# A change to a kernel

A Trainium2 kernel in raw Bass. Each change is traced through the code before it is run; then its result is given, and at the end why.

## The inputs

From the reference program:

~~~python
D_MODEL = 1024
BATCH = 1
SEQ = 1024
DEPTH = 1
PLE_DIM = 256
BRANCH_WIDTH = D_MODEL // 2
HEAD_DIM = 128
RET_HEADS = BRANCH_WIDTH // HEAD_DIM
GDN_HEADS = BRANCH_WIDTH // HEAD_DIM
LRU_WIDTH = BRANCH_WIDTH
LRU_BLOCKS = 8
LRU_C = 8.0
CONV_WIDTH = 4
CHUNK = 64
N_BRANCHES = 3
ROPE_BASE = 10000.0
N_EXPERTS = 64
TOP_K = 8
N_GROUPS = 8
TOPK_GROUPS = 4
EXPERT_FF = 256
SHARED_FF = 256
ROUTED_SCALE = 2.5
MOE_BLOCK = 256
LN_EPS = 1e-5
DN_ALPHA = (2 * DEPTH) ** 0.25
DN_BETA = (8 * DEPTH) ** -0.25
IN_SPLITS = (BRANCH_WIDTH, BRANCH_WIDTH, BRANCH_WIDTH, BRANCH_WIDTH,
             3 * BRANCH_WIDTH, BRANCH_WIDTH, GDN_HEADS, GDN_HEADS,
             LRU_WIDTH, LRU_WIDTH,
             N_BRANCHES * D_MODEL)
D_IN = sum(IN_SPLITS)
kernel_name = 'hybrid_ret_gdn_rglru_moe_deepnorm'
~~~

The reference program's inputs, by name, type and shape:

~~~text
x: float32 [1, 1024, 1024]
p: float32 [1, 1, 1024, 256]
ln_in_g: float32 [1024]
ln_in_b: float32 [1024]
w_in: float32 [1, 1024, 8200]
b_in: float32 [1, 8200]
ret_norm_g: float32 [1, 512]
ret_norm_b: float32 [1, 512]
gdn_conv_w: float32 [1, 4, 1536]
gdn_a_log: float32 [1, 4]
gdn_dt_bias: float32 [1, 4]
gdn_norm_g: float32 [1, 128]
lru_conv_w: float32 [1, 4, 512]
lru_conv_b: float32 [1, 512]
lru_w_r: float32 [1, 8, 64, 64]
lru_b_r: float32 [1, 512]
lru_w_i: float32 [1, 8, 64, 64]
lru_b_i: float32 [1, 512]
lru_lambda: float32 [1, 512]
w_branch: float32 [1, 3, 512, 1024]
w_out: float32 [1, 1024, 1024]
ln1_g: float32 [1, 1024]
ln1_b: float32 [1, 1024]
router_w: float32 [1, 1024, 64]
router_b: float32 [1, 64]
exp_w_gu: float32 [1, 64, 1024, 512]
exp_w_down: float32 [1, 64, 256, 1024]
sh_w_gu: float32 [1, 1024, 512]
sh_w_down: float32 [1, 256, 1024]
ple_w_e: float32 [1, 256, 1024]
ple_w_g: float32 [1, 1024, 1024]
ple_b_g: float32 [1, 1024]
ln2_g: float32 [1, 1024]
ln2_b: float32 [1, 1024]
~~~

## The kernel

This version passes the check below. Parts that the changes do not touch are left out, as marked.

~~~python
import math
from contextlib import ExitStack
import numpy as np
import concourse.bass as bass
from concourse import mybir
F32 = mybir.dt.float32
I32 = mybir.dt.int32
ALU = mybir.AluOpType
ACT = mybir.ActivationFunctionType
AX = mybir.AxisListType
P = 128
SEQ = 1024
D = 1024
NT = SEQ // P
KD = D // P
W = 512
H = 4
CH = W // P
HALF = 512
HP = P // 2
NE = 64
FF = 256
# ... lines 23 to 35 left out
ALPHA = 2.0 ** 0.25
# ... lines 37 to 45 left out
COLS = {}
def _col_plan():
    at = 0
# ... lines 49 to 55 left out
CONSTS = {}
def rank_rows(r):
    for last, rows in ((2, 216), (4, 192), (8, 176), (16, 168), (24, 152), (32, 144), (36, 136)):
# ... lines 59 to 61 left out
def place_order():
# ... lines 63 to 65 left out
    at = {r: (i + 0.5) / len(double) for i, r in enumerate(double)}
# ... lines 67 to 71 left out
def _const_plan():
    at = 0
# ... lines 74 to 81 left out
def constant_table():
    out = np.zeros((P, N_CONSTS), np.float32)
    def put(name, a):
        at, n = CONSTS[name]
# ... lines 86 to 114 left out
def chained(eng, sem, start=0):
# ... lines 116 to 121 left out
ARENA = 53000
def build(nc, a, out):
    ctx = ExitStack()
    with ctx:
        stage_sems = []
        def sem(name):
            stage_sems.append(nc.alloc_semaphore(name=name))
            return stage_sems[-1]
        A = ctx.enter_context(nc.sbuf_tensor("arena", [P, ARENA], F32))
        PS = ctx.enter_context(nc.psum_tensor("banks", [P, 8, 512], F32))
# ... lines 132 to 140 left out
        def carve(n, at=None):
            at0 = top[0] if at is None else at
            if at is None:
                top[0] += n
            assert at0 + n <= ARENA, (at0, n)
            return A[:, at0:at0 + n]
        cst = carve(N_CONSTS)
        cols = carve(N_COLS)
        def const(name):
            at, n = CONSTS[name]
            return cst[:, at:at + n]
        def col(name, i, n=1):
            at, _ = COLS[name]
# ... lines 154 to 158 left out
        hT = carve(KD * SEQ).rearrange("p (k s) -> p k s", k=KD)
# ... lines 160 to 165 left out
        o_w = [nc.alloc_semaphore(name=f"o_w{i}") for i in range(2)]
# ... lines 167 to 171 left out
        G_RING = base + 3 * CH * PADS + 2 * NT * W
        G_Y = G_RING + 2 * KD * W
        L_RAW = ARENA - CH * PADS - CH * SEQ
        L_YL = ARENA - CH * SEQ
        O_W = ARENA - KD * D
# ... lines 177 to 181 left out
        wo = [carve(KD * HALF, O_W + j * KD * HALF).rearrange("p (k n) -> p k n", k=KD) for j in range(2)]
        R_GROUPS = (C_RQ, C_RK, C_RV, C_RG, C_LX, C_LG)
        G_GROUPS = (C_QKV, C_QKV + W, C_QKV + 2 * W, C_GG)
        def lay(start, end):
            at = [start]
# ... lines 187 to 198 left out
        def ln_stats(v, link, src, st, mv, t):
            for j in range(2):
                link(nc.vector.bn_stats(st[:, t, j, :], src[:, t, j * HALF:(j + 1) * HALF]))
            return nc.vector.bn_aggr(mv[:, t, :], st[:, t, :, :])
        def ln_apply(link, dst, t, mv, rstd, g_row, b_row):
            link(nc.vector.scalar_tensor_tensor(dst[:, t, :], dst[:, t, :], mv[:, t, 0:1], g_row, ALU.subtract, ALU.mult))
            return nc.vector.scalar_tensor_tensor(dst[:, t, :], dst[:, t, :], rstd[:, t:t + 1], b_row, ALU.mult, ALU.add)
# ... lines 206 to 279 left out
        def ret_tensor(pe):
# ... lines 281 to 287 left out
            def turn_tile(t):
                pe.wait_ge(a_h, t + 1)
                for j in range(2):
                    i = 2 * t + j
                    if i >= 4:
                        pe.wait_ge(a_hT, i - 3)
                    for c in range(4):
                        k = 4 * j + c
                        last = nc.tensor.transpose(PS[:, 4 + i % 4, c * P:(c + 1) * P], h_in[:, t, k * P:(k + 1) * P], ident)
                    last.then_inc(a_tp, 1)
# ... lines 298 to 328 left out
            def tile_in(t):
# ... lines 330 to 343 left out
                for hh in range(H):
                    hs = slice(hh * P, (hh + 1) * P)
# ... lines 346 to 348 left out
            for t in range(NT):
# ... lines 350 to 354 left out
                for hh in range(H):
                    hs = slice(hh * P, (hh + 1) * P)
# ... lines 357 to 364 left out
                for hh in range(H):
                    hs = slice(hh * P, (hh + 1) * P)
# ... lines 367 to 377 left out
                for hh in range(H):
                    hs = slice(hh * P, (hh + 1) * P)
                    last = nc.tensor.transpose(PS[:, 7, hs], on_r[:, hs], ident)
                last.then_inc(r_to, 1)
        def ret_scalar(act):
# ... lines 383 to 387 left out
            for i in range(2 * NT):
                t, j = i // 2, i % 2
                act.wait_ge(a_tp, i + 1)
                nc.scalar.activation(hT[:, 4 * j:4 * j + 4, t * P:(t + 1) * P],
                                     PS[:, 4 + i % 4, :].rearrange("p (c s) -> p c s", c=4), ACT.Copy).then_inc(a_hT, 1)
# ... lines 393 to 410 left out
            def turned(t):
# ... lines 412 to 415 left out
                nc.scalar.activation(qTs, PS[:, 2, :], ACT.Copy).then_inc(r_qT, 1)
                act.wait_ge(r_tk, t + 1)
                nc.scalar.activation(kTs, PS[:, 3, :], ACT.Copy).then_inc(r_kT, 1)
            turned(0)
            for t in range(NT):
# ... lines 421 to 427 left out
                for hh in range(H):
                    hs = slice(hh * P, (hh + 1) * P)
# ... lines 430 to 432 left out
        def ret_vector(v):
# ... lines 434 to 438 left out
            def apply(t):
                v.wait_ge(a_rstd, 2 * t + 3)
                ln_apply(link, h_in, t, mv_in, rstd_in, g_row_in, b_row_in).then_inc(a_h, 1)
# ... lines 442 to 446 left out
            for t in range(NT):
                v.wait_ge(a_x[t // 2], 16)
                ln_stats(v, link, h_in, st_in, mv_in, t).then_inc(a_stat, 1)
# ... lines 450 to 480 left out
            for t in range(NT):
# ... lines 482 to 487 left out
                if t + 1 < NT:
                    v.wait_ge(r_dS, t + 1)
                    for hh in range(H):
                        hs = slice(hh * P, (hh + 1) * P)
# ... lines 492 to 564 left out
        (l_par, l_chain, l_z, l_exp, l_lam, l_xc, l_gate, l_gev, l_mz, l_th, l_a, l_in, l_sq,
         l_y, l_st) = (sem("l_" + n) for n in (
# ... lines 567 to 572 left out
        S = [X[:, i, :] for i in range(2)]
# ... lines 574 to 580 left out
        PAIRS = KD // 2
        UNITS = PAIRS * 3
# ... lines 583 to 602 left out
        (g_par, g_grp, g_job, g_ev, g_chain, g_cv, g_si, g_sqr, g_rows, g_rowsb, g_small, g_nea, g_bae, g_act, g_ssn, g_rn, g_sm, g_cum,
         g_cume, g_exp, g_fac, g_one) = (sem("g_" + n) for n in (
             "par", "grp", "job", "ev", "chain", "cv", "si", "sqr", "rows", "rows_sb", "small", "nea", "bae", "act", "ssn", "rn", "sm",
             "cum", "cume", "exp", "fac", "one"))
        p_bc = [sem(f"p_broadcast{i}") for i in range(3)]
        (p_tk, p_tv, p_fb, p_rt, p_rs, p_rd, p_kq, p_kk, p_kbT, p_em, p_eg, p_Ee, p_k, p_v, p_B, p_at, p_qd, p_X0) = (sem("p_" + n) for n in (
            "tk", "tv", "factor_cols", "rows_turned", "rows_in_sbuf", "rows_out", "kq", "kk", "kbT", "em", "eg", "Ee", "k", "v", "B", "at", "qd", "X0"))
        (i_M, i_P, i_Pc, i_U, i_X, i_T, i_Tc, i_Td) = (sem("i_" + n) for n in ("mask", "P", "Pc", "U", "X", "T", "Tc", "Td"))
        BY_BLOCK = (LEVELS - 2) * NT
        (c_wT, c_wTc, c_vn, c_vnc, c_o, c_dS, c_S, c_sq, c_ss, c_rs, c_on, c_to, c_y) = (sem("c_" + n) for n in (
# ... lines 613 to 850 left out
        def gdn_scalar(act):
            def evacuate(job):
                c, half = job // 2, job % 2
                act.wait_ge(g_job, job + 1)
                hs = slice(half * HALF, (half + 1) * HALF)
# ... lines 856 to 907 left out
            nc.scalar.activation(row_sb, PS[0:2 * NT * H, 3, P:2 * P], ACT.Copy).then_inc(p_rs, 1)
# ... lines 909 to 922 left out
            def turned(i):
                act.wait_ge(i_T, i - BY_BLOCK + 1)
                nc.scalar.activation(Xt[:, i % NT, :], PS[:, i % 2, :], ACT.Copy).then_inc(i_Td, 1)
            for i in range(NT, LEVELS * NT + 2):
                if i < LEVELS * NT:
# ... lines 928 to 932 left out
                    if i < (LEVELS - 1) * NT:
                        nc.scalar.activation(Pm[i % 2], PS[:, 2 + i % 2, :], ACT.Copy).then_inc(i_Pc, 1)
                    else:
                        nc.scalar.activation(Pm[i % 2][HP:P, 0:H * HP], PS[HP:P, 2 + i % 2, 0:H * HP], ACT.Copy).then_inc(i_Pc, 1)
                if BY_BLOCK <= i - 2 < (LEVELS - 1) * NT:
                    turned(i - 2)
            def w_rows(t):
# ... lines 940 to 942 left out
                nc.scalar.activation(nwT[t % 2], PS[:, 2, :], ACT.Copy).then_inc(c_wTc, 1)
            act.wait_ge(p_qd, NT)
            w_rows(0)
            for t in range(NT):
# ... lines 947 to 949 left out
                nc.scalar.activation(vnew[t % 2], PS[:, 3, :], ACT.Copy).then_inc(c_vnc, 1)
# ... lines 951 to 956 left out
        def gdn_vector(v):
# ... lines 958 to 1000 left out
            def conv(c):
# ... lines 1002 to 1007 left out
                dst = ctmp[c % 2]
# ... lines 1009 to 1032 left out
            def row_factors():
# ... lines 1034 to 1036 left out
                nc.vector.tensor_tensor(kdf, gl, gcC, ALU.subtract).then_inc(g_cume, 1)
# ... lines 1038 to 1070 left out
            def first_level(t):
                v.wait_ge(i_M, t + 1)
                nc.vector.tensor_tensor(heads(Xt[:, t, :]), eye4, heads(Bt[t % 2]), ALU.subtract).then_inc(p_X0, 1)
# ... lines 1074 to 1107 left out
            for i in range(NT, LEVELS * NT):
# ... lines 1109 to 1112 left out
                if s < LEVELS - 1:
                    nc.vector.tensor_tensor(X[:, t, :], X[:, t, :], PS[:, 4 + i % 2, :], ALU.subtract).then_inc(i_X, 1)
                else:
                    dst = heads(Xt[0:HP, t, :])[:, :, HP:P]
                    nc.vector.tensor_tensor(dst, dst, PS[0:HP, 4 + i % 2, 0:H * HP].rearrange("p (h c) -> p h c", h=H),
                                            ALU.subtract).then_inc(i_X, 1)
# ... lines 1119 to 1199 left out
        mT = carve(KD * SEQ).rearrange("p (k s) -> p k s", k=KD)
# ... lines 1201 to 1210 left out
        br_v = take(HALF)
# ... lines 1212 to 1221 left out
        m_y2 = sem("m_y_lru")
        m_y = sem("m_y_ret")
        m_clear = sem("m_cleared")
        m_p, m_b, m_act, m_dve, m_t, m_s, m_acc, m_chain, m_bc, m_bd, m_bt, m_bs = (sem("m_" + n) for n in (
# ... lines 1226 to 1235 left out
        def mix_sync(sp):
# ... lines 1237 to 1242 left out
            for j, last in ((0, 4), (1, 6)):
                sp.wait_ge(m_p, 7 * (UNITS - 1) + last)
                sp.dma_start(wo[j], wv[:, :, j * HALF:(j + 1) * HALF]).then_inc(o_w[j], 16)
        def gate_product(pe, i, idx, lhs, rhs):
            g = 7 * i + idx
            if g >= 4:
                pi, pidx = (g - 4) // 7, (g - 4) % 7
                if pidx == 0:
                    pe.wait_ge(m_act, 5 * pi + 1)
                else:
                    pe.wait_ge(m_dve, 7 * pi + (0, 1, 2, 3, 5, 6, 7)[pidx])
# ... lines 1254 to 1257 left out
            last.then_inc(m_p, 1)
        def branch_product(pe, i, idx, lhs, rhs):
            g = 7 * i + idx
            if g >= 4:
                pi, pidx = (g - 4) // 7, (g - 4) % 7
                if pidx == 0:
                    pe.wait_ge(m_bc, pi + 1)
                else:
                    pe.wait_ge(m_bd, 7 * pi + (0, 1, 2, 3, 5, 6, 7)[pidx])
# ... lines 1267 to 1312 left out
        def mix_scalar(act):
# ... lines 1314 to 1316 left out
            for i in range(UNITS):
# ... lines 1318 to 1322 left out
                act.wait_ge(m_p, 7 * i + 1)
                if i:
                    act.wait_ge(m_acc, 4 * i)
                nc.scalar.activation(sg[0, 1], PS[:, 7 * i % 4, :], ACT.Copy).then_inc(m_act, 1)
# ... lines 1327 to 1331 left out
                nc.scalar.activation(br[0, 1], PS[:, 4 + 7 * i % 4, :], ACT.Copy).then_inc(m_bc, 1)
        def weight_sums(v, i, which):
            w = wm[i % 2]
            S1, S2, S3, S4 = WS
            dst, x, y, op = {1: (S1, quarter(w, 1, 0), quarter(w, 1, 1), ALU.add),
# ... lines 1337 to 1343 left out
            nc.vector.tensor_tensor(dst, x, y, op).then_inc(m_s, 1)
        def branch_weight_sums(v, i):
# ... lines 1346 to 1352 left out
            nc.vector.tensor_tensor(S2, S1, branch_quarter(w, 0, 0), ALU.subtract).then_inc(m_bs, 1)
            nc.vector.tensor_tensor(S3, branch_quarter(w, 0, 0), branch_quarter(w, 1, 0), ALU.subtract).then_inc(m_bs, 1)
            v.wait_ge(m_bs, 4 * i + 2)
            nc.vector.tensor_tensor(S4, branch_quarter(w, 0, 1), S2, ALU.subtract).then_inc(m_bs, 1)
        def branch_token_sums(v, b):
# ... lines 1358 to 1364 left out
            nc.vector.tensor_tensor(T1, branch_tokens(n, 0, 1), branch_tokens(n, 0, 0), ALU.subtract).then_inc(m_bt, 1)
            v.wait_ge(m_bt, 4 * b + 1)
            nc.vector.tensor_tensor(T2, branch_tokens(n, 1, 1), T1, ALU.subtract).then_inc(m_bt, 1)
            nc.vector.tensor_tensor(T3, branch_tokens(n, 1, 1), branch_tokens(n, 0, 1), ALU.subtract).then_inc(m_bt, 1)
            v.wait_ge(m_bt, 4 * b + 2)
            nc.vector.tensor_tensor(T4, branch_tokens(n, 1, 0), T2, ALU.subtract).then_inc(m_bt, 1)
        def mix_vector(v):
            link = chained(v, m_chain, 1)
            T1, T2, T3, T4 = TS
            for k in range(4):
                nc.vector.tensor_tensor(T2[:, k, :], tokens(1, 1)[:, k, :], T1[:, k, :], ALU.subtract).then_inc(m_t, 1)
            weight_sums(v, 0, 3)
            nc.vector.tensor_tensor(T3, tokens(1, 1), tokens(0, 1), ALU.subtract).then_inc(m_t, 1)
            weight_sums(v, 0, 4)
            v.wait_ge(m_t, 4)
            nc.vector.tensor_tensor(T4, tokens(1, 0), T2, ALU.subtract).then_inc(m_t, 1)
            for i in range(UNITS):
                if i == 2:
                    v.wait_ge(m_clear, 1)
                def add(idx, dst, src):
                    v.wait_ge(m_p, 7 * i + idx + 1)
                    nc.vector.tensor_tensor(dst, src, PS[:, (7 * i + idx) % 4, :], ALU.add).then_inc(m_dve, 1)
# ... lines 1387 to 1400 left out
                if i + 1 < UNITS:
                    for which in (1, 2, 3, 4):
                        weight_sums(v, i + 1, which)
                def branch_add(idx, dst, src):
                    v.wait_ge(m_b, 7 * i + idx + 1)
                    nc.vector.tensor_tensor(dst, src, PS[:, 4 + (7 * i + idx) % 4, :], ALU.add).then_inc(m_bd, 1)
                def gated(q, added):
                    c, half = BLOCKS[q]
                    v.wait_ge(m_act, 5 * i + 2 + q)
                    v.wait_ge(m_bd, 7 * i + added)
                    dst = mT[:, i % PAIRS * 2 + c, half * HALF:(half + 1) * HALF]
                    if i < PAIRS:
                        nc.vector.tensor_tensor(dst, br[c, half], sg[c, half], ALU.mult).then_inc(m_acc, 1)
                    else:
                        link(nc.vector.tensor_tensor(br[c, half], br[c, half], sg[c, half], ALU.mult))
                        v.wait_ge(m_acc, 4 * (i - PAIRS) + q + 1)
                        nc.vector.tensor_tensor(dst, dst, br[c, half], ALU.add).then_inc(m_acc, 1)
                v.wait_ge(m_bc, i + 1)
                branch_add(1, br_v, br[0, 1])
                branch_add(2, br[0, 0], br[0, 1])
                v.wait_ge(m_bd, 7 * i + 1)
                branch_add(3, br[1, 0], br_v)
                gated(0, 2)
                v.wait_ge(m_bd, 7 * i + 3)
                branch_add(4, br[1, 1], br[1, 0])
                branch_add(4, br_v, br_v)
# ... lines 1427 to 1429 left out
                v.wait_ge(m_bd, 7 * i + 5)
                branch_add(6, br[0, 1], br_v)
                gated(3, 7)
                if i + 1 < UNITS:
# ... lines 1434 to 1436 left out
        def mix_gpsimd(pool):
            pool.wait_ge(m_b, 1)
            pool.wait_ge(m_acc, 1)
# ... lines 1440 to 1444 left out
        with nc.Block() as block:
# ... lines 1446 to 1471 left out
            R3, R3_END = O_W, ARENA - 540
# ... lines 1473 to 1479 left out
            take = lay(R2, R3)
            g_row, b_row = take(D), take(D)
            st = take(NT * 12).rearrange("p (t j s) -> p t j s", t=NT, j=2)
            mv = take(NT * 2).rearrange("p (t s) -> p t s", t=NT)
            rstd = take(NT)
# ... lines 1485 to 1488 left out
            E_GU = R2 + 3264
            assert E_GU == R2 + 2 * D + NT * 15 + KD * NE + NE + NT * NG * NG + NT
            sh_gu = take(KD * 2 * FF).rearrange("p (k n) -> p k n", k=KD)
            sh_dn = take(2 * D).rearrange("p (f n) -> p f n", f=2)
            E_ROWS = E_GU + KD * 2 * FF + 2 * D
# ... lines 1494 to 1511 left out
            assert CONSTS["level"][0] + 2 * D <= CONSTS["ranks"][0]
            wg = carve(KD * D, base).rearrange("p (j k n) -> p j k n", j=2, k=KD)
            take = lay(R3, R3_END)
# ... lines 1515 to 1518 left out
            pg = [carve(HALF, R3 + i * HALF) for i in range(2)]
            GU, DN = KD * 2 * FF, 2 * D
            NS = NE - 1
            gu = [carve(GU, at).rearrange("p (k n) -> p k n", k=KD) for at in (E_GU, base, base + GU, hT_at, hT_at + GU)]
            dn = [carve(DN, at).rearrange("p (f n) -> p f n", f=2) for at in [E_GU + GU] + [AC + i * DN for i in range(RING - 1)]]
            sl, hidT = ([carve(2 * rank_rows(0), R2 + (2 * n + i) * 2 * rank_rows(0)) for i in range(2)] for n in range(2))
            rows_at = lay(E_ROWS, R3)
# ... lines 1526 to 1531 left out
            assert 8 * rank_rows(0) <= 2 * D and rank_rows(0) <= 224
            xT = [carve(X_SIZE, R3 + 2048 + i * X_SIZE) for i in range(2)]
            yoA = [carve(D, at) for at in (R3, R2 + 2 * D)]
            yoB = [carve(D, at) for at in (R3 + D, R3 + 2048 + 2 * X_SIZE)]
            assert 2048 + 2 * X_SIZE + D <= 2 * SEQ + NT * PLE + 2 * SEQ + D
            take = lay(R3 + 2 * SEQ + NT * PLE + 2 * SEQ + D, R3_END)
# ... lines 1538 to 1542 left out
            n_stats = carve(NT * 12, R2 + 2 * D).rearrange("p (t j s) -> p t j s", t=NT, j=2)
            n_mv = carve(NT * 2, R2 + 2 * D + NT * 12).rearrange("p (t s) -> p t s", t=NT)
            n_rs = carve(NT, R2 + 2 * D + NT * 14)
            o_par, o_h = sem("o_params"), [sem(f"o_h{i}") for i in range(2)]
            o_job, o_res, o_chain, o_stat, o_rstd, o_n, o_tp, o_hT, o_st = (sem("o_" + n) for n in (
                "job", "res", "chain", "stat", "rstd", "norm", "tp", "hT", "st"))
# ... lines 1549 to 1554 stand in the diff
            f_gu, f_sl, f_up, f_hid, f_dn, f_acc, f_tp, f_pT, f_pl, f_lg, f_sg, f_pr, f_chain, f_sl2, f_slq, f_stp, f_int = (
                sem("f_" + n) for n in ("gu", "sl", "up", "hid", "dn", "acc", "tp", "pT", "pl", "lg", "sg", "pr", "chain",
                                        "slots_in", "slots_quad", "slots_t", "slots_int"))
            f_st = [sem(f"f_st{i}") for i in range(NT // 2)]
            x_wg, x_wd = ([sem(f"x_w{n}{i}") for i in range(RING)] for n in "gd")
            x_inA, x_inB = ([sem(f"x_in{n}{i}") for i in range(2)] for n in "AB")
            (x_gate, x_xt, x_xa, x_xv, x_g, x_u, x_sl, x_hid, x_dn, x_ya, x_yv, x_out) = (sem("x_" + n) for n in (
                "gate", "xt", "xa", "xv", "g", "u", "sl", "hid", "dn", "ya", "yv", "out"))
            (s_w, s_idx, s_in, s_gate, s_xt, s_xe, s_gu, s_sl, s_hid, s_dn, s_y, s_out) = (sem("s_" + n) for n in (
                "w", "idx", "in", "gate", "xt", "xe", "gu", "sl", "hid", "dn", "y", "out"))
            x_ht, x_hc = sem("x_hid_turned"), sem("x_hid_columns")
            x_clean = sem("x_clean")
            n_go, n_par, n_in = sem("n_go"), sem("n_par"), [sem(f"n_in{i}") for i in range(NT)]
            n_chain, n_stat, n_rstd, n_out, n_st, n_mean, n_sq = (sem("n_" + n) for n in (
                "chain", "stat", "rstd", "out", "st", "mean", "square"))
# ... lines 1570 to 1604 left out
            def _(sp):
# ... lines 1606 to 1608 left out
                sp.dma_start(h[:, 0:4, :], h_d[:, 0:4, :]).then_inc(o_h[0], 16)
                sp.wait_ge(m_b, 7 * UNITS)
                sp.dma_start(h[:, 4:NT, :], h_d[:, 4:NT, :]).then_inc(o_h[1], 16)
                sp.dma_start(g_row, row("ln1_g", 0, D)).then_inc(o_par, 16)
                sp.dma_start(b_row, row("ln1_b", 0, D)).then_inc(o_par, 16)
                sp.dma_start(wr, a["router_w"].rearrange("(k p) e -> p k e", p=P)).then_inc(e_par, 16)
                sp.dma_start(rb, row("router_b", 0, NE)).then_inc(e_par, 16)
                sp.wait_ge(m_acc, 4 * UNITS)
                sp.dma_start(ltg, a["before"].rearrange("(a n) -> a n", a=1).broadcast_to([P, NT * NG * NG])).then_inc(e_par, 16)
                sp.dma_start(tok_id, a["token_id"]).then_inc(e_par, 16)
                sp.dma_start(sh_gu, a["sh_w_gu"].rearrange("(k p) n -> p k n", p=P)).then_inc(f_w, 16)
                sp.dma_start(sh_dn, a["sh_w_down"].rearrange("(f p) n -> p f n", p=P)).then_inc(f_w, 16)
                def permuted_out(t):
                    sp.wait_ge(o_perm, t + 1)
# ... lines 1623 to 1629 stand in the diff
                for j in range(2):
                    sp.dma_start(wg[:, j, :, :], wg_v[:, :, j * HALF:(j + 1) * HALF]).then_inc(f_wg, 16)
                permuted_out(NT - 2)
                permuted_out(NT - 1)
                sp.wait_ge(o_n, NT)
                sp.dma_start(hx_d[0:SEQ, :].rearrange("(t p) d -> p t d", p=P), h).then_inc(o_st, 16)
# ... lines 1636 to 1640 left out
                def gate_up_in(r):
# ... lines 1642 to 1644 left out
                    elif r == 1:
                        sp.wait_ge(f_pl, 2 * NT)
                    elif r < RING:
# ... lines 1648 to 1651 left out
                def down_in(r):
# ... lines 1653 to 1655 left out
                    elif r:
# ... lines 1657 to 1701 left out
            def _(pe):
                def turn_tile(t):
                    pe.wait_ge(o_n, t + 1)
                    for j in range(2):
                        i = 2 * t + j
                        if i >= 2:
                            pe.wait_ge(o_hT, i - 1)
                        for c in range(4):
                            k = 4 * j + c
                            last = nc.tensor.transpose(PS[:, i % 2, c * P:(c + 1) * P], h[:, t, k * P:(k + 1) * P], ident)
                        last.then_inc(o_tp, 1)
                def logits(t):
                    pe.wait_ge(o_hT, 2 * t + 2)
                    for k in range(KD):
                        last = nc.tensor.matmul(PS[:, 2, t * NE:(t + 1) * NE], hT[:, k, t * P:(t + 1) * P], wr[:, k, :],
                                                start=(k == 0), stop=(k == KD - 1))
                    last.then_inc(e_lg, 1)
                def shared_gate_up(q, part):
                    half, f = q // 2, q % 2
                    for k in range(KD):
                        last = nc.tensor.matmul(PS[:, 4 + 2 * (q % 2) + part, :],
# ... lines 1723 to 1761 stand in the diff
                pe.wait_ge(f_up, 1)
                shared_gate_up(2, 1)
                pe.wait_ge(e_msk, 1)
                nc.tensor.matmul(PS[:, 0, :], strict, rep, start=True, stop=True)
                nc.tensor.matmul(PS[:, 1, :], ones, rep, start=True, stop=True).then_inc(e_tot, 1)
# ... lines 1767 to 1801 left out
                for q in range(2 * NT):
# ... lines 1803 to 1809 left out
                    for k in range(KD):
                        last = nc.tensor.matmul(PS[:, 6 + q % 2, :], hT[:, k, t * P:(t + 1) * P], wg[:, j, k, :],
# ... lines 1812 to 1847 left out
                def down_four(weights, hid, n, bank):
                    for f in range(2):
                        for j in range(2):
                            at = 64 * j + 32 * f
                            last = nc.tensor.matmul(PS[at:at + n, bank, :], hid[:, f, P:P + n], weights[:, f, j * HALF:(j + 1) * HALF],
                                                    start=True, stop=True, tile_position=(0, at))
# ... lines 1854 to 1879 left out
                for r in range(NS):
# ... lines 1881 to 1900 left out
                    elif more(r) > 32:
                        down_two(dn[r % RING], by_f(hidT[r % 2], n), more(r), pair(r)).then_inc(x_dn, 1)
                    elif more(r):
                        down_four(dn[r % RING], by_f(hidT[r % 2], n), more(r), pair(r)).then_inc(x_dn, 1)
                n = n_spills(pe)
                with pe.Fori(0, n) as j:
# ... lines 1907 to 1919 left out
                    gate_up(gu[RING - 1], by_k(xT[1], P), P, 2, 0)
                    gate_up(gu[RING - 1], by_k(xT[1], P), P, 2, 1).then_inc(s_gu, 1)
                    pe.wait_ge(s_hid, j + 1)
                    pe.wait_ge(x_ya, chunks(NS))
                    pe.wait_ge(x_yv, chunks(NS))
                    pe.wait_ge(s_y, 2 * j + 2)
# ... lines 1926 to 1933 stand in the diff
                    if j:
                        act.wait_ge(o_n, t + 1)
                        if t >= 2:
                            act.wait_ge(o_sp[t % 2], 16 * (t // 2))
                        nc.scalar.activation(hp[t % 2].rearrange("p (q c j) -> p q c j", q=4, c=QC),
                                             h[:, t, :].rearrange("p (c q j) -> p q c j", q=4, c=QC), ACT.Copy).then_inc(o_perm, 1)
                act.wait_ge(e_lg, NT)
                nc.scalar.activation(sc, PS[:, 2, :], ACT.Sigmoid).then_inc(e_sc, 1)
                for q in range(4):
# ... lines 1943 to 1948 left out
                    nc.scalar.activation(up[q % 2], PS[:, 5 + 2 * (q % 2), :], ACT.Copy).then_inc(f_up, 1)
                for i in range(NT // 2):
                    act.wait_ge(f_tp, i + 1)
                    nc.scalar.activation(pT[:, :, 2 * i * P:(2 * i + 2) * P].rearrange("p f (t s) -> p t f s", t=2),
                                         PS[:, 4 + i % 2, :].rearrange("p (t f s) -> p t f s", t=2, f=2),
                                         ACT.Copy).then_inc(f_pT, 1)
# ... lines 1955 to 1957 left out
                def y_half(r, out, gate, n, c, bank):
# ... lines 1959 to 1962 left out
                    last = nc.scalar.activation(out[r % 2][0:n, 0:HALF], PS[0:n, bank, :], ACT.Copy, scale=gate[r % 2][0:n, :])
                    if n <= 32:
                        last = nc.scalar.activation(out[r % 2][0:n, HALF:2 * HALF], PS[64:64 + n, bank, :], ACT.Copy,
# ... lines 1966 to 1971 left out
                for r in range(NS):
# ... lines 1973 to 1983 left out
                    if not more(r):
# ... lines 1985 to 1987 left out
                        nc.scalar.activation(hidT[r % 2][:, 0:2 * P], PS[:, pair(r) + 1, 0:2 * P], ACT.Copy).then_inc(x_hc, 1)
                outputs(NS - 1)
                n = n_spills(act)
                with act.Fori(0, n) as j:
                    act.wait_ge(s_xt, j + 1)
                    nc.scalar.activation(by_k(xT[1], P)[:, 0:4, :], bank4(0, P), ACT.Copy).then_inc(s_xe, 1)
# ... lines 1994 to 1997 left out
                    nc.scalar.activation(yo_spill[:, 0:HALF], PS[:, 6, :], ACT.Copy, scale=gate_spill).then_inc(s_y, 1)
                for t in range(ON_DVE, NT):
                    i = t - ON_DVE
                    act.wait_ge(n_in[t], 16)
                    if i:
                        act.wait_ge(n_sq, i)
                    nc.scalar.activation(n_junk[0], acc[:, t, :], ACT.Copy, scale=-1.0 / D, accum_out=n_neg[:, t:t + 1]).then_inc(n_mean, 1)
                    act.wait_ge(n_mean, i + 1)
                    nc.scalar.activation(n_junk[1], acc[:, t, :], ACT.Square, bias=n_neg[:, t:t + 1],
                                         accum_out=n_sum[:, t:t + 1]).then_inc(n_sq, 1)
# ... lines 2008 to 2030 stand in the diff
                link(nc.vector.tensor_tensor(strict, upper, ident, ALU.subtract))
                v.wait_ge(e_par, 64)
                v.wait_ge(e_sc, 1)
                s3 = sel.rearrange("p (t e) -> p t e", t=NT)
                link(nc.vector.tensor_tensor(s3, sc.rearrange("p (t e) -> p t e", t=NT),
# ... lines 2036 to 2081 left out
                link(nc.vector.tensor_tensor(upto[0:NE, :], upto[0:NE, :], eq_e[0:NE, :], ALU.subtract))
# ... lines 2083 to 2091 left out
                link(nc.vector.tensor_tensor(spill, cnt, cap_e, ALU.subtract))
# ... lines 2093 to 2101 left out
                link(nc.vector.tensor_tensor(spill, cnt, nblk, ALU.subtract))
                link(nc.vector.tensor_scalar(spill, spill, float(P), float((2 * NS + 1) * P), ALU.mult, ALU.add))
                link(nc.vector.tensor_tensor(spill, spill, cap_e, ALU.subtract))
                link(nc.vector.tensor_tensor(spill, spill, base_e, ALU.subtract))
# ... lines 2106 to 2119 left out
                for q in range(2 * NT):
                    t, j = q // 2, q % 2
                    v.wait_ge(f_dn, q + 1)
                    dst = acc[:, t, j * HALF:(j + 1) * HALF]
                    nc.vector.scalar_tensor_tensor(dst, dst, ALPHA, PS[:, 6 + q % 2, :], ALU.mult, ALU.add).then_inc(f_acc, 1)
# ... lines 2125 to 2147 left out
                for q in range(2 * NT):
# ... lines 2149 to 2152 left out
                    dst = acc[:, t, j * HALF:(j + 1) * HALF]
                    nc.vector.tensor_tensor(dst, dst, pg[q % 2], ALU.add).then_inc(f_pr, 1)
# ... lines 2155 to 2163 left out
                def y_half(r, out, gate, n, c, bank):
# ... lines 2165 to 2168 left out
                    if n <= 32:
                        v.wait_ge(x_ya, c + 1)
                        for j in range(2):
                            dst = out[r % 2][0:n, j * HALF:(j + 1) * HALF]
                            last = nc.vector.scalar_tensor_tensor(dst, PS[64 * j + 32:64 * j + 32 + n, bank, :], g, dst,
# ... lines 2174 to 2231 left out
                for t in range(ON_DVE):
                    v.wait_ge(n_in[t], 16)
                    ln_stats(v, link, acc, n_stats, n_mv, t).then_inc(n_stat, 1)
                v.wait_ge(n_par, 32)
                for t in range(NT):
                    v.wait_ge(n_rstd, 2 * (t + 1))
                    if t < ON_DVE:
                        link(nc.vector.scalar_tensor_tensor(acc[:, t, :], acc[:, t, :], n_mv[:, t, 0:1], n_g, ALU.subtract, ALU.mult))
# ... lines 2240 to 2244 left out
            def _(pool):
                for t in range(NT):
                    rstd_tile(pool, rstd, mv, t, o_stat, o_rstd, 0)
                for q in range(4):
                    half, f = q // 2, q % 2
                    hs = hid[:, f, half * HALF:(half + 1) * HALF]
                    pool.wait_ge(f_sl, q + 1)
                    pool.wait_ge(f_up, q + 1)
                    nc.gpsimd.tensor_tensor(hs, hs, up[q % 2], ALU.mult).then_inc(f_hid, 1)
# ... lines 2254 to 2263 left out
                def gather(rows, table, at, n, done, last=SEQ - 1):
                    nc.gpsimd.indirect_dma_start(
                        out=rows[0:n, :], out_offset=None, in_=table,
                        in_offset=bass.IndirectOffsetOnAxis(ap=at, axis=0),
                        bounds_check=last, oob_is_err=False).then_inc(done, 16)
# ... lines 2269 to 2282 left out
                def add_place(r):
# ... lines 2284 to 2286 left out
                    else:
                        for done in f_st:
                            pool.wait_ge(done, 32)
# ... lines 2290 to 2300 left out
                nc.gpsimd.memset(carve(8 * QD + 6 * QD, E_ROWS), 0.0).then_inc(x_clean, 1)
# ... lines 2302 to 2353 left out
def lay_out(inputs):
# ... lines 2355 to 2358 left out
    def put(name, v):
        at, n = COLS[name]
# ... lines 2361 to 2379 left out
    before = np.broadcast_to(np.arange(NG)[None, :] < np.arange(NG)[:, None], (NT, NG, NG))
# ... lines 2381 to 2397 left out
~~~

## The check

Each version is built for the chip and then run in the instruction-level simulator with its race detector on. The run must end, and the outputs must be finite and agree with the reference within bounds. A version can fail by a data race, a semaphore race, a deadlock, NaN or inf, wrong values, a read of memory that it has not written, or a refusal by the build. The simulator fills memory that was never written with NaN and refuses most reads of bytes that still belong to an earlier tile.

## Change 1, to the kernel above

~~~diff
--- before.py
+++ after.py
@@ -1549,6 +1549,21 @@
             e_par, e_lg, e_sc, e_chain, e_g, e_st, e_msk, e_tot, e_cnt, e_rank, e_cap, e_cols, e_rows, e_tab, e_pos = (
                 sem("e_" + n) for n in ("par", "logits", "scores", "chain", "gates", "store", "mask", "totals", "count", "rank",
                                         "capacity", "cols", "rows", "tables", "pos"))
+            o_s, o_t, o_u = (sem("o_" + n) for n in ("weight_sums", "token_sums", "first_copied"))
+            OS = {i: carve(4 * HALF, at).rearrange("p (k n) -> p k n", k=4) for i, at in ((1, G_Y), (2, G_Y + 4 * HALF), (4, E_ROWS))}
+            OS[3] = wo[1][:, 0:4, :]
+            o_sum = carve(HALF, E_ROWS + 4 * HALF)
+            assert E_ROWS + 5 * HALF <= G_Y and G_Y + 8 * HALF <= R3
+            OPAIRS = NT // 2
+            O_IDX = (0, 2, 4, 1, 3, 5, 6)
+            O_DONE = {0: 1, 2: 2, 4: 4, 1: 5, 3: 7, 5: 9, 6: 11}
+            def out_quarter(c, j):
+                return wo[c][:, 4 * j:4 * j + 4, :]
+            def mixed(i, j, half):
+                return mT[:, 4 * j:4 * j + 4, (2 * i + half) * P:(2 * i + half + 1) * P]
+            def mixed_sum(i, x):
+                half, j = (x - 1) // 2, (x - 1) % 2
+                return hT[:, 4 * j:4 * j + 4, (2 * i + half) * P:(2 * i + half + 1) * P]
             o_perm, o_sp = sem("o_perm"), [sem(f"o_store_perm{i}") for i in range(2)]
             e_slots = [sem(f"e_slots{i}") for i in range(2)]
             f_w, f_p, f_bg, f_wg, f_we = (sem("f_" + n) for n in ("w", "p", "bg", "wg", "we"))
@@ -1623,7 +1638,7 @@
                     sp.dma_start(hp_d[t * P:(t + 1) * P, :], hp[t % 2]).then_inc(o_sp[t % 2], 16)
                 for t in range(NT - 2):
                     permuted_out(t)
-                sp.wait_ge(o_job, 2 * NT)
+                sp.wait_ge(o_job, 7 * OPAIRS)
                 sp.dma_start(pt, a["p"].rearrange("(t p) n -> p t n", p=P)).then_inc(f_p, 16)
                 sp.dma_start(bg_row, row("ple_b_g", 0, D)).then_inc(f_bg, 16)
                 wg_v = a["ple_w_g"].rearrange("(k p) n -> p k n", p=P)
@@ -1723,39 +1738,67 @@
                                                 sh_gu[:, k, part * FF + f * P:part * FF + (f + 1) * P],
                                                 hT[:, k, half * HALF:(half + 1) * HALF], start=(k == 0), stop=(k == KD - 1))
                     last.then_inc(f_gu, 1)
-                pe.wait_ge(m_acc, 4 * UNITS - 1)
-                pe.wait_ge(m_bd, 7 * UNITS - 1)
-                for job in range(2 * NT):
-                    t, j = job // 2, job % 2
-                    if job < 2:
-                        pe.wait_ge(o_w[j], 16)
-                    if job == 3:
+                def out_product(i, at):
+                    n, idx = 7 * i + at, O_IDX[at]
+                    if n >= 4:
+                        pi, pat = (n - 4) // 7, (n - 4) % 7
+                        pe.wait_ge(o_res, 11 * pi + O_DONE[O_IDX[pat]])
+                        if pat == 0:
+                            pe.wait_ge(o_u, pi + 1)
+                    else:
+                        pe.wait_ge(m_bd, 7 * UNITS - 7 + (3, 5, 6, 7)[n])
+                    x = mixed(i, *{0: (0, 0), 2: (1, 0), 6: (1, 1)}[idx]) if idx in (0, 2, 6) else mixed_sum(i, {4: 1, 1: 2, 3: 3, 5: 4}[idx])
+                    w = out_quarter(*{0: (0, 0), 2: (0, 1), 5: (1, 1)}[idx]) if idx in (0, 2, 5) else OS[{4: 1, 1: 2, 3: 3, 6: 4}[idx]]
+                    for k in range(4):
+                        last = nc.tensor.matmul(PS[:, 4 + n % 4, :], x[:, k, :], w[:, k, :], start=(k == 0), stop=(k == 3))
+                    last.then_inc(o_job, 1)
+                pe.wait_ge(m_acc, 4 * (UNITS - 2))
+                for i in range(OPAIRS):
+                    if i == 0:
+                        pe.wait_ge(o_w[0], 16)
+                    out_product(i, 0)
+                    if i == 0:
+                        pe.wait_ge(m_acc, 4 * UNITS - 1)
+                    if i == OPAIRS // 2:
                         pe.wait_ge(m_acc, 4 * UNITS)
-                    if job >= 4:
-                        pe.wait_ge(o_res, job - 3)
-                    for k in range(KD):
-                        last = nc.tensor.matmul(PS[:, 4 + job % 4, :], mT[:, k, t * P:(t + 1) * P],
-                                                wo[j][:, k, :], start=(k == 0), stop=(k == KD - 1))
-                    last.then_inc(o_job, 1)
-                    if j and t >= 2:
-                        turn_tile(t - 2)
-                    if j and t == 3:
+                    out_product(i, 1)
+                    pe.wait_ge(o_s, 1)
+                    pe.wait_ge(o_t, 4 * i + 1)
+                    out_product(i, 2)
+                    pe.wait_ge(o_s, 2)
+                    pe.wait_ge(o_t, 4 * i + 2)
+                    out_product(i, 3)
+                    pe.wait_ge(o_s, 3)
+                    pe.wait_ge(o_t, 4 * i + 3)
+                    out_product(i, 4)
+                    pe.wait_ge(o_w[1], 16)
+                    pe.wait_ge(o_t, 4 * i + 4)
+                    out_product(i, 5)
+                    pe.wait_ge(o_s, 4)
+                    out_product(i, 6)
+                    if i:
+                        turn_tile(2 * i - 2)
+                        turn_tile(2 * i - 1)
+                    if i == 2:
                         pe.wait_ge(e_par, 64)
-                    if j and t >= 3:
-                        logits(t - 3)
+                    if i >= 2:
+                        logits(2 * i - 4)
+                        logits(2 * i - 3)
+                last = 11 * (OPAIRS - 1)
                 pe.wait_ge(f_w, 32)
-                pe.wait_ge(o_res, 13)
+                pe.wait_ge(o_res, last + O_DONE[1])
                 shared_gate_up(0, 0)
                 turn_tile(NT - 2)
-                logits(NT - 3)
-                pe.wait_ge(o_res, 14)
+                logits(NT - 4)
+                pe.wait_ge(o_res, last + O_DONE[3])
                 shared_gate_up(0, 1)
                 turn_tile(NT - 1)
+                logits(NT - 3)
                 logits(NT - 2)
-                pe.wait_ge(o_res, 15)
+                pe.wait_ge(o_res, last + O_DONE[5])
                 shared_gate_up(1, 0)
                 logits(NT - 1)
-                pe.wait_ge(o_res, 16)
+                pe.wait_ge(o_res, last + O_DONE[6])
                 shared_gate_up(1, 1)
                 pe.wait_ge(f_sl, 1)
                 shared_gate_up(2, 0)
@@ -1926,8 +1969,19 @@
                     down(dn[RING - 1], by_f(hidT[1], P), 0, P, 6).then_inc(s_dn, 1)
             @block.scalar
             def _(act):
+                def first_copied(i):
+                    if i == 0:
+                        act.wait_ge(m_acc, 4 * UNITS)
+                    else:
+                        act.wait_ge(o_res, 11 * (i - 1) + 7)
+                    act.wait_ge(o_job, 7 * i + 1)
+                    nc.scalar.activation(o_sum, PS[:, 4 + 7 * i % 4, :], ACT.Copy).then_inc(o_u, 1)
+                first_copied(0)
+                first_copied(1)
                 for i in range(2 * NT):
                     t, j = i // 2, i % 2
+                    if i in (4, 8):
+                        first_copied(i // 4 + 1)
                     act.wait_ge(o_tp, i + 1)
                     nc.scalar.activation(hT[:, 4 * j:4 * j + 4, t * P:(t + 1) * P],
                                          PS[:, i % 2, :].rearrange("p (c s) -> p c s", c=4), ACT.Copy).then_inc(o_hT, 1)
@@ -2008,23 +2062,106 @@
             @block.vector
             def _(v):
                 link = chained(v, o_chain)
-                for job in range(2 * NT):
-                    t, j = job // 2, job % 2
-                    if job in (0, NT):
-                        v.wait_ge(o_h[job // NT], 16)
-                    v.wait_ge(o_job, job + 1)
-                    hs = h[:, t, j * HALF:(j + 1) * HALF]
-                    nc.vector.scalar_tensor_tensor(hs, hs, ALPHA, PS[:, 4 + job % 4, :], ALU.mult, ALU.add).then_inc(o_res, 1)
-                    if j:
-                        v.wait_ge(o_res, job + 1)
-                        ln_stats(v, link, h, st, mv, t).then_inc(o_stat, 1)
-                        if t == 1:
-                            v.wait_ge(o_par, 32)
-                        if t:
-                            v.wait_ge(o_rstd, 2 * t)
-                            ln_apply(link, h, t - 1, mv, rstd, g_row, b_row).then_inc(o_n, 1)
-                v.wait_ge(o_rstd, 2 * NT)
-                ln_apply(link, h, NT - 1, mv, rstd, g_row, b_row).then_inc(o_n, 1)
+                o_u2 = br_v
+                def out_weight_sum(x):
+                    v.wait_ge(o_w[1], 16)
+                    if x == 1:
+                        nc.vector.tensor_tensor(OS[1], out_quarter(1, 0), out_quarter(1, 1), ALU.add).then_inc(o_s, 1)
+                    elif x == 2:
+                        v.wait_ge(o_s, 1)
+                        v.wait_ge(o_w[0], 16)
+                        nc.vector.tensor_tensor(OS[2], OS[1], out_quarter(0, 0), ALU.subtract).then_inc(o_s, 1)
+                    elif x == 3:
+                        nc.vector.tensor_tensor(OS[3], out_quarter(0, 0), out_quarter(1, 0), ALU.subtract).then_inc(o_s, 1)
+                    else:
+                        v.wait_ge(o_s, 2)
+                        nc.vector.tensor_tensor(OS[4], out_quarter(0, 1), OS[2], ALU.subtract).then_inc(o_s, 1)
+                def out_token_sum(i, x):
+                    dst = mixed_sum(i, x)
+                    if x == 1:
+                        nc.vector.tensor_tensor(dst, mixed(i, 0, 1), mixed(i, 0, 0), ALU.subtract).then_inc(o_t, 1)
+                    elif x == 2:
+                        v.wait_ge(o_t, 4 * i + 1)
+                        nc.vector.tensor_tensor(dst, mixed(i, 1, 1), mixed_sum(i, 1), ALU.subtract).then_inc(o_t, 1)
+                    elif x == 3:
+                        nc.vector.tensor_tensor(dst, mixed(i, 1, 1), mixed(i, 0, 1), ALU.subtract).then_inc(o_t, 1)
+                    else:
+                        v.wait_ge(o_t, 4 * i + 2)
+                        nc.vector.tensor_tensor(dst, mixed(i, 1, 0), mixed_sum(i, 2), ALU.subtract).then_inc(o_t, 1)
+                def out_ops(i, at):
+                    idx = O_IDX[at]
+                    def hs(c, half):
+                        return h[:, 2 * i + half, c * HALF:(c + 1) * HALF]
+                    def ready(n):
+                        v.wait_ge(o_res, 11 * i + n)
+                    v.wait_ge(o_job, 7 * i + at + 1)
+                    ps = PS[:, 4 + (7 * i + at) % 4, :]
+                    if idx in (0, 4, 5):
+                        for c, half in {0: ((0, 0),), 4: ((1, 1), (0, 1)), 5: ((1, 0),)}[idx]:
+                            nc.vector.scalar_tensor_tensor(hs(c, half), hs(c, half), ALPHA, ps, ALU.mult, ALU.add).then_inc(o_res, 1)
+                        if idx == 5:
+                            ready(9)
+                            nc.vector.tensor_tensor(hs(1, 0), hs(1, 0), o_u2, ALU.add).then_inc(o_res, 1)
+                    elif idx == 2:
+                        ready(1)
+                        nc.vector.tensor_tensor(hs(0, 0), hs(0, 0), ps, ALU.add).then_inc(o_res, 1)
+                    elif idx == 1:
+                        v.wait_ge(o_u, i + 1)
+                        nc.vector.tensor_tensor(o_sum, o_sum, ps, ALU.add).then_inc(o_res, 1)
+                        ready(5)
+                        nc.vector.tensor_tensor(hs(0, 1), hs(0, 1), o_sum, ALU.add).then_inc(o_res, 1)
+                    elif idx == 3:
+                        nc.vector.tensor_tensor(o_u2, o_sum, ps, ALU.add).then_inc(o_res, 1)
+                        ready(7)
+                        nc.vector.tensor_tensor(hs(1, 1), hs(1, 1), o_u2, ALU.add).then_inc(o_res, 1)
+                    else:
+                        ready(6)
+                        nc.vector.tensor_tensor(hs(0, 1), hs(0, 1), ps, ALU.add).then_inc(o_res, 1)
+                def norm_stats(t, done):
+                    v.wait_ge(o_res, done)
+                    ln_stats(v, link, h, st, mv, t).then_inc(o_stat, 1)
+                def norm_apply(t):
+                    if t == 0:
+                        v.wait_ge(o_par, 32)
+                    v.wait_ge(o_rstd, 2 * t + 2)
+                    ln_apply(link, h, t, mv, rstd, g_row, b_row).then_inc(o_n, 1)
+                v.wait_ge(m_p, 7 * UNITS)
+                v.wait_ge(m_acc, 4 * UNITS)
+                out_weight_sum(1)
+                out_token_sum(0, 1)
+                out_token_sum(0, 2)
+                for i in range(OPAIRS):
+                    if i % 2 == 0:
+                        v.wait_ge(o_h[i // 2], 16)
+                    out_ops(i, 0)
+                    if i == 0:
+                        out_weight_sum(2)
+                    else:
+                        norm_apply(2 * i - 2)
+                    out_ops(i, 1)
+                    if i == 0:
+                        out_weight_sum(3)
+                        out_token_sum(0, 3)
+                    out_ops(i, 2)
+                    if i:
+                        norm_apply(2 * i - 1)
+                    else:
+                        out_token_sum(0, 4)
+                        out_weight_sum(4)
+                    out_ops(i, 3)
+                    if i + 1 < OPAIRS:
+                        out_token_sum(i + 1, 1)
+                        out_token_sum(i + 1, 2)
+                    out_ops(i, 4)
+                    if i + 1 < OPAIRS:
+                        out_token_sum(i + 1, 3)
+                        out_token_sum(i + 1, 4)
+                    out_ops(i, 5)
+                    norm_stats(2 * i, 11 * i + 10)
+                    out_ops(i, 6)
+                    norm_stats(2 * i + 1, 11 * i + 11)
+                norm_apply(NT - 2)
+                norm_apply(NT - 1)
                 link = chained(v, e_chain)
                 nc.vector.memset(one_e, 1.0)
                 nc.vector.memset(ones, 1.0)
~~~

### Trace

1. Hunks in order.
 - Names: sems `o_s`, `o_t`, `o_u`; `OS[1]`, `OS[2]` at `G_Y`; `OS[4]` and `o_sum` at `E_ROWS`; `OS[3]` over `wo[1][:, 0:4, :]`; product order `O_IDX`; counts `O_DONE`; helper views of `wo`, `mT`, `hT`.
 - Sync: the wait before the `pt` load becomes `o_job` >= 28.
 - PE: 16 products become 4 pairs of 7, banks 4 to 7; transposes, logits and tail waits move.
 - ACT: `first_copied` moves the first product to `o_sum`, interleaved with the `hT` copies.
 - DVE: weight sums, token sums, 11 `o_res` increments per pair, and moved norms, with `o_u2 = br_v`.

2. Algebra. Let Ahj be token half h and K half j, and Bjc be K half j and column half c, numbered from 1. The weight sums are S1=B12+B22, S2=S1-B11, S3=B11-B12, S4=B21-S2. The token sums are T1=A21-A11, T2=A22-T1, T3=A22-A21, T4=A12-T2. The products are idx 0: A11·B11; 2: A12·B21; 4: T1·S1; 1: T2·S2; 3: T3·S3; 5: T4·B22; 6: A22·S4. The code forms C11=p0+p2, C(h2,c1)=p0+p1+p4+p6, C(h1,c2)=p0+p1+p3+p5 and C(h2,c2)=p0+p1+p3+p4. Expanding C(h1,c2): p0+p1 plus p3 leaves T2·B22 to be replaced by A12·B22 plus A11·B12, and p5=(A12-T2)·B22 supplies exactly that. T4's reversed sign is met by an add. The Winograd identities hold.

3. `o_res` counts. In order: idx 0 gives 1; idx 2 gives 2; idx 4 gives 3, 4; idx 1 gives 5, 6; idx 3 gives 7, 8; idx 5 gives 9, 10; idx 6 gives 11. `O_DONE` names the last PSUM read of each: 1, 2, 4, 5, 7, 9, 11. They match. Since VectorE is strict FIFO, a value of 7 covers the earlier increments too.

4. DVE hazards on the same engine. `ready(1)` precedes the second write of hs(0,0). `ready(5)` covers count 4 on hs(0,1) and the new `o_sum`. `ready(7)` covers `o_u2` and hs(1,1). `ready(9)` covers hs(1,0), and `ready(6)` covers hs(0,1). Stats wait for 11i+10 and 11i+11, when both halves of each tile are final. `o_u2` is rewritten by the next pair only after the 11i+10 wait, past its last read.

5. Does a product overwrite a bank too soon? The last branch unit starts at g=77, so its idx 3, 4, 5, 6 use banks 4, 5, 6, 7. The `m_bd` counts for them are 3, 5, 6, 7, exactly the tuple for n=0..3. Then n=4 waits for `o_res` 1 and `o_u` 1. In the middle, n=11 waits for 12 and `o_u` 2. At the end, n=27 waits for idx 1's sibling at n-4=23, pair 3 pat 2, giving 33+4. Each n waits for its bank's previous tenant.

6. Tail banks. n=24, 25, 26, 27 land in banks 4, 5, 6, 7 with idx 1, 3, 5, 6. The shared gate products wait for `O_DONE[1]`, `[3]`, `[5]`, `[6]` before the same banks. `logits(3)` in pair 3 has waited for `o_hT` 8, so `shared_gate_up(0, 0)` has its four tiles; `logits(7)` covers the second half.

7. Is `mT` complete when read? `m_acc` 40 closes units 0 to 9, which hold K chunks 0 to 3, as product 0 needs. The 47 wait precedes chunks 4 to 7 for tokens 0 to 127. The last block `gated(3, 7)` is `br[0, 1]` by its add, the second token half, and 48 is waited at pair 2. DVE waits for 48 before any token sum.

8. `hT` reuse. Token sums land over the old `hT`; `v.wait_ge(m_p, 7 * UNITS)` puts them behind the last gate product. ACT later writes the final transpose of pair i-1's tiles after `o_tp`, incremented by PE after all products of pair i. PE matmuls complete in program order, so the sums are dead by then.

9. Sums reaching PE. The `o_s` order is 1, 2, 3, 4 and the `o_t` order per pair is T1 to T4. PE's `o_s` and `o_t` waits before positions 2 to 6 name exactly those values. S3 overwrites quarter (1,0), whose sole reader S1 was waited for by `v.wait_ge(o_s, 1)`. No product takes quarter (1,0).

10. Is there a cycle through ACT? It does `first_copied(0)`, `(1)`, four `hT` copies, `(2)`, four copies, `(3)`, then the rest. Tiles 0 and 1 are turned after pair 1 and tiles 2 and 3 after pair 2, before product 21. `first_copied(2)` needs `o_job` 15 and `o_res` 18; neither depends on tile 2's copies. `first_copied(3)` needs 22 and 29, which come before tiles 4 and 5 are turned. The norms of tiles 0 and 1 need pair 0's stats. The order is acyclic.

11. `o_sum`. ACT rewrites it after `o_res` 11(i-1)+7, the last read. DVE reads it after `o_u` i+1. E_ROWS tenants written after routing follow PE's wait for 33+11. Whether `hp` or another tenant of that area lives there earlier is decided in left-out lines.

12. `br_v` as `o_u2`: sync loads `ltg`, `tok_id`, `sh_gu` and `sh_dn` after `m_acc` 48, while `o_u2` lives on. The start of mix's `take` is left out, so overlap cannot be decided.

13. Bank sharing by readers. `first_copied(i)` and `out_ops(i, 0)` both read bank 4+7i%4 after `o_job` 7i+1, and nothing orders ACT against DVE. For i=0, DVE has three large sums first. For i=1, both may start together at `o_job` 8. The Trainium skill's PSUM page says a ScalarE read with a VectorE read in one bank and quadrant collides on silicon. Neither writes, so no bytes are changed by either access. Whether the simulator's detector counts two reads is not shown, and this is the one access pair without a closing line.

14. `o_job` 28 frees `wo` before `pt`; PE waited for `o_s` 4, which orders DVE's `wo` reads. `G_Y` to `G_Y`+4096 is overwritten after `m_acc` 48, with the branch products finished. New DVE operands take at most one PSUM tensor, and outputs are fp32 SBUF. Both are legal.

15. Weighing: arithmetic, counts, bank reuse and progress close. The riskiest access is the double read in step 13, which would be a bank conflict if reads count; next is `br_v` in step 12, also a race. No printed line forces a failure, and for writes the bank is closed by `pe.wait_ge(o_u, pi + 1)`. A pass is expected, with B as the leading alternative.

Verdict before the run: it passes the check (chance of passing: 64 in 100).

### Result

The version failed with a data race.

~~~text
PsumBankConflict: PSUM bank conflict (core 0): DVE READ(banks) and the earlier Activation READ(banks) both use PSUM bank 4, partitions 0-31, and nothing orders them: the earlier instruction is Activation instruction #368 and engine DVE is only synchronized with Activation instructions through #367.
Prior Instruction I-11825 : ACT Activation wait:S[o_job]>=1 out=[dt.float32@arena_set+39570:[[53000, 128], [1, 512]]] in=[dt.float32@banks_set+2048:[[4096, 128], [1, 512]], 0, 1, 0] func=ActivationFunctionType.Copy  update:S[o_first_copied]++1
Current Instruction I-12757 : DVE TensorScalarPtr wait:S[o_job]>=1 out=[dt.float32@arena_set+19922:[[53000, 128], [1, 512]]] in=[dt.float32@arena_set+19922:[[53000, 128], [1, 512]], 1.189207115002721, dt.float32@banks_set+2048:[[4096, 128], [1, 512]]] op0=AluOpType.mult reverse0=False op1=AluOpType.add reverse1=False apply_transpose=False is_tensor_scalar_addr=False is_scalar_tensor_tensor=True is_tensor_tensor_scan=False negate_second_output=False  update:S[o_res]++1
~~~

## Trying a fix

Step 13 found this fault. Activation instruction #368 is `first_copied(0)` into `o_sum`; the DVE instruction is idx 0 in `out_ops(0, 0)`. Both wait only for `o_job` >= 1 and read bank 4 at +2048. Later pairs repeat it in banks 7, 6 and 5.

~~~diff
--- before.py
+++ after.py
@@ -2096,4 +2096,6 @@
                         v.wait_ge(o_res, 11 * i + n)
                     v.wait_ge(o_job, 7 * i + at + 1)
+                    if at == 0:
+                        v.wait_ge(o_u, i + 1)
                     ps = PS[:, 4 + (7 * i + at) % 4, :]
                     if idx in (0, 4, 5):
~~~

Waiting for `o_u` i+1 puts the ACT read before the DVE read in all four pairs. No cycle appears: `first_copied(i)` needs earlier `o_res` counts and `o_job` 7i+1, and the `hT` copies before it need norms that DVE issues in pair i-1. The counts stay unchanged. The remaining risk is a hidden second fault, chiefly `br_v` or the `E_ROWS` area, whose placement rests on left-out lines. Chance of passing: 80 in 100.

The patched version passed the check.

The run confirms that the added `o_u` wait orders the reads; the patched version was not run on a chip. "Both wait only for `o_job` >= 1" is false: `first_copied(0)` also waits for `m_acc` 48, and VectorE for `m_acc` and `o_h`, but none orders the two reads. The patch cures the fault: VectorE's idx 0 step, and the VectorE work queued behind it, now follows ScalarE's copy, and the overlap of the two reads that it gives up is the one the bank rule forbids. One wait serves all four pairs.

## Why change 1 failed

The deciding rule is in the message and in the Trainium skill's PSUM page, which agree: two engines may not access one bank × quadrant at once, reads against reads included. By that page an overlap on a chip raises `PSUM_COLLISION` (status 1004), and colliding readers mostly get wrong data. Before the change VectorE alone read each output product, and PE reused the bank after `o_res`. With the patch, PE's `o_res` wait on the idx 0 read implies `o_u`.

The trace in hindsight. Step 13 found the exact pair and then let it go. "Neither writes, so no bytes are changed by either access" misses the damage: the PSUM page lists a ScalarE read with a VectorE read among the pairings that raised the error on 20/20 executes. "Whether the simulator's detector counts two reads is not shown" left open whether a stated rule is enforced; the result shows that the race detector counts two unordered reads of one bank. "DVE has three large sums first" is timing, not order.

Step 15 then called the bank closed "for writes" by `pe.wait_ge(o_u, pi + 1)`, a wait on PE that cannot order ACT against DVE. Its "No printed line forces a failure" is false, since the printed lines leave the two reads of one bank unordered.

Step 5's description of n=27 is muddled: n=23 is idx 4, and the value 33+4 is right. Step 9 calls S1 the sole reader of quarter (1,0), but S3 also reads it, in place; this is harmless. The `br_v` doubt of step 12 applies equally to the patched version, which passed.

To carry over. When a change makes two engines access one PSUM bank in the same quadrant, whether they read or write and whether or not the addresses match, look for an order between the two accesses. It may be a direct wait or a chain of waits through another engine. A common wait on the matmul, or a later PE wait on both, does not keep two reads of the bank apart.
